# Two-layer transformer forward pass with attention mixers and gated feed-forward blocks

A Trainium2 kernel in Tile, and a series of changes to it. Each change is traced through the code, then its result is given.

The kernel runs 256 tokens through two layers, each a mixer followed by a gated feed-forward block. Weight chunks arrive by DMA as `raw`, are split into `whi` and `wlo` (three slots each), and feed TensorE matmuls into eight one-bank PSUM tiles, four tagged "acc" and four tagged "at". Many evacuations are Python generators stepped by `tick`, so the place of a `tick` fixes where their Scalar and Vector instructions stand in program order; data dependencies and semaphores follow from that order. `down` forms each half of the output columns from "plain" items plus six groups of "seven" products that save multiplications, and `done` and `added` evacuate the banks. `passage` then normalises the result and adds it to the residual `self.x`.

## The inputs

The reference program's inputs, by name, type and shape:

~~~text
x: float32 [1, 256, 2048]
l0_mix_pre: float32 [2048]
l0_w_in: float32 [2048, 4608]
l0_q_norm: float32 [128]
l0_k_norm: float32 [128]
l0_w_out: float32 [2048, 2048]
l0_mix_post: float32 [2048]
l0_ffn_pre: float32 [2048]
l0_w_up: float32 [2048, 11264]
l0_conv_w: float32 [3, 5632]
l0_conv_b: float32 [5632]
l0_w_down: float32 [5632, 2048]
l0_ffn_post: float32 [2048]
l1_mix_pre: float32 [2048]
l1_w_in: float32 [2048, 1088]
l1_q_a_norm: float32 [512]
l1_kv_a_norm: float32 [512]
l1_w_uq: float32 [512, 3072]
l1_w_ukv: float32 [512, 4096]
l1_w_out: float32 [2048, 2048]
l1_mix_post: float32 [2048]
l1_ffn_pre: float32 [2048]
l1_w_up: float32 [2048, 11264]
l1_conv_w: float32 [3, 5632]
l1_conv_b: float32 [5632]
l1_w_down: float32 [5632, 2048]
l1_ffn_post: float32 [2048]
~~~

## The kernel

This version passes the check below. Parts that the changes do not touch are left out, as marked.

~~~python
from collections import deque
from contextlib import ExitStack
import numpy as np
import concourse.bass as bass
import concourse.tile as tile
from concourse import mybir
F32 = mybir.dt.float32
F32R = mybir.dt.float32r
BF16 = mybir.dt.bfloat16
AF = mybir.ActivationFunctionType
ALU = mybir.AluOpType
AX = mybir.AxisListType
P = 128
T = 256
D = 2048
KD = D // P
DFF = 5632
KF = DFF // P
NFG = DFF // 512
HD = 128
EPS = 1e-6
NEG = -1e30
HOLD = 3
LAGS = 3, 2, 1
XM = 0, 1, 3, 2
ROWS = 31, 31
PAIRS = 6
LEAD = 5, 1
def down_order(h):
    plain = [("plain", p, o) for o in range(2) for p in range(PAIRS, KF // 2)]
    out, plain = plain[:LEAD[h]], deque(plain[LEAD[h]:])
    for p in range(PAIRS):
        for j in (0, None, None, 1, None, 2, 3, None):
            out.append(plain.popleft() if j is None else ("seven", p, j))
    return out + list(plain)
class Seven:
    def __init__(self, a, b):
        self.srcs, self.raw = (a, b), None
    def load(self, model):
        if self.raw is None:
            self.raw = []
            for src, tag in zip(self.srcs, "ab"):
                raw = model.room.tile([P, 1024], F32, tag=f"seven_{tag}", name=f"seven_{tag}", bufs=1)
                model.nc.sync.dma_start(out=raw, in_=src)
                self.raw.append(raw)
    def step(self, model, j):
        a, b = self.raw
        return (a, a, b, self.t2)[j] if j else a
    def sums(self, model):
        nc = model.nc
        a, b = self.raw
        self.t2 = model.room.tile([P, 512], F32, tag="seven_t", name="seven_t", bufs=1)
        a0, a1, b0, b1 = a[:, :512], a[:, 512:], b[:, :512], b[:, 512:]
        for out, x, y in ((a0, b0, a0), (self.t2, b1, a0), (a1, a1, self.t2), (b0, b1, b0)):
            nc.vector.tensor_tensor(out=out, in0=x, in1=y, op=ALU.subtract)
G_NAMES = ["l0_mix_pre", "l0_ffn_pre", "l1_mix_pre", "l1_ffn_pre",
           "l0_conv_w", "l0_conv_b", "l1_conv_w", "l1_conv_b"]
G_COLS = [16] * 4 + [3 * KF, KF] * 2
G_AT = {n: sum(G_COLS[:i]) for i, n in enumerate(G_NAMES)}
G_ALL = sum(G_COLS)
class Model:
    def __init__(self, ctx, tc, a, out):
        self.tc, self.nc, self.a, self.out = tc, tc.nc, a, out
        self.soon, self.bg, self.running = [], deque(), []
        self.held = deque()
        self.gate, self.lead, self.led = (), None, 8
        pool = lambda name, **k: ctx.enter_context(tc.tile_pool(name=name, **k))
        self.const = pool("const", bufs=1)
        self.act = pool("act", bufs=1)
        self.wp = pool("wp", bufs=1)
        self.small = pool("small", bufs=2)
        self.ps = pool("ps", bufs=4, space=bass.MemoryType.PSUM)
    def now(self, gen, after=()):
        self.soon.append((gen, tuple(after)))
        return gen
    def later(self, gen, after=()):
        self.bg.append((gen, tuple(after)))
        return gen
    def alive(self, gen):
        return gen in self.running or any(g is gen for g, _ in self.soon) or any(g is gen for g, _ in self.bg)
    def ready(self, after):
        return not any(self.alive(g) for g in after)
    def tick(self, width=4):
        for item in list(self.soon):
            if self.ready(item[1]) and next(item[0], StopIteration) is StopIteration:
                self.soon.remove(item)
        while self.bg and len(self.running) < width and self.ready(self.bg[0][1]):
            self.running.append(self.bg.popleft()[0])
        for g in list(self.running):
            if next(g, StopIteration) is StopIteration:
                self.running.remove(g)
    def finish(self, gen):
        while self.alive(gen):
            self.tick()
    def drain(self):
        while self.soon or self.bg or self.running:
            self.tick()
    def plan(self, chunks):
        self.chunks = list(chunks)
        self.at = 0
        self.made = {}
        self.loaded = {}
    def _load(self, i):
# ... lines 104 to 109 left out
        raw = self.wp.tile([P, 1024], F32, tag="raw", name="raw", bufs=4)
        self.nc.sync.dma_start(out=raw, in_=self.chunks[i])
        self.loaded[i] = raw
    def _split(self, i, parts=1):
# ... lines 114 to 120 left out
        hi = self.wp.tile([P, 1024], F32R, tag="whi", name="whi", bufs=3)
        lo = self.wp.tile([P, 1024], F32R, tag="wlo", name="wlo", bufs=3)
# ... lines 123 to 131 left out
        self.made[i] = (hi, lo)
    def behind(self, instructions):
        stack = ExitStack()
        for ins in instructions:
            stack.enter_context(self.tc.issue_after(ins.ins))
        return stack
    def weights(self, upto=None):
        i = self.at
        if upto is None:
            upto = i + (2 if self.lead else 3)
            self.follow()
        for j in range(i, upto):
            self._split(j)
        for j in range(upto, i + 6):
            self._load(j) if j < upto + 4 else None
        self.at += 1
        return self.made.pop(i)
    def follow(self):
        if self.lead and not next(self.lead, False):
            self.lead, self.gate = None, ()
    def psum(self, tag, dtype=F32):
        return self.ps.tile([P, 512], dtype, tag=tag, name="ps", bufs=4)
    def warm(self, n):
        ps = self.psum("acc")
        for _ in range(n):
            self.tc.keep_in_program_order(
                self.nc.tensor.matmul(ps[:, :T], self.zeros[:, :P], self.zeros, start=True, stop=True))
    def acc(self, n):
        while self.held and sum(k for _, k in self.held) + n > 4:
            self.finish(self.held.popleft()[0])
        return [self.psum("acc") for _ in range(n)]
    def evac(self, gen, n, after=()):
        self.now(gen, after)
        self.held.append((gen, n))
        return gen
    def mm3(self, ps, lh, ll, rh, rl, start, stop):
        mm = self.nc.tensor.matmul
        mm(ps, lh, rh, start=start, stop=False)
        mm(ps, lh, rl, start=False, stop=False)
        mm(ps, ll, rh, start=False, stop=stop)
    def proj_t(self, nk, x, tag, rows=0):
        mm = self.nc.tensor.matmul
        out = [self.psum(tag) for _ in range(4)]
        for c in range(nk // 2):
            hi, lo = self.weights()
            for i in range(4):
                s = [slice(kk * 512 + i * P, kk * 512 + (i + 1) * P) for kk in range(2)]
                order = (0, 1, 2, 3) if 4 * c + i < rows else (0, 2, 1, 3)
                for n in order:
                    part, kk = divmod(n, 2)
                    k = 2 * c + kk
                    if part == 0:
                        mm(out[i], hi[:, s[kk]], x(k), start=k == 0, stop=False)
                    else:
                        mm(out[i][:, :T], lo[:, s[kk]], x(k)[:, :T], start=False, stop=k == nk - 1)
            self.tick()
        return out
    def proj_tok(self, nk, x, order=None, before={}, hold=0):
        out = self.acc(2)
        order = order or list(range(nk))
        n = nk // 2
        def chunk(c, t, w):
            ts = slice(t * P, (t + 1) * P)
            for kk in range(2):
                k = 2 * c + kk
                s = slice(kk * 512, (kk + 1) * 512)
                xh, xl = x(order[k])
                self.mm3(out[t], xh[:, ts], xl[:, ts], w[0][:, s], w[1][:, s], k == 0, k == nk - 1)
        for c in range(n - hold):
            if c in before:
                before[c]()
            w = self.weights()
            for t in range(2):
                chunk(c, t, w)
            self.tick()
        if hold:
            last = self.at + hold
            ws = [self.weights(last) for _ in range(hold)]
            for t in range(2):
                for c in range(n - hold, n):
                    chunk(c, t, ws[c - n + hold])
        return out
    def proj_pair(self, x):
        ps, = self.acc(1)
        v = ps.rearrange("p (i t) -> p i t", i=2)
        hi, lo = self.weights()
# ... lines 218 to 224 left out
    def turn(self, out, x):
        self.tc.keep_in_program_order(self.nc.tensor.transpose(out, x, self.ident_r))
    def turn_whole(self, out, x):
        self.tc.keep_in_program_order(self.nc.tensor.transpose(out, x, self.ident))
    def joined(self, sp, out, ps):
        b = sp.tile([P, T], F32, tag="half", name="half", bufs=2)
        self.nc.scalar.copy(b, ps[:, T:])
        self.nc.vector.tensor_tensor(out=out, in0=ps[:, :T], in1=b, op=ALU.add)
        return out
    def col(self, tag, n=1, bufs=2):
        return self.small.tile([P, n], F32, tag=tag, name=tag, bufs=bufs)
    def heron(self, s, v, r):
        nc = self.nc
        nc.vector.tensor_tensor(out=r, in0=s, in1=s, op=ALU.mult)
        nc.vector.tensor_tensor(out=r, in0=r, in1=v, op=ALU.add)
        nc.vector.reciprocal(out=r, in_=r)
        nc.vector.scalar_tensor_tensor(out=r, in0=s, scalar=2.0, in1=r, op0=ALU.mult, op1=ALU.mult)
    def rstd_over(self, ss, r, n, dim):
# ... lines 243 to 245 left out
        out = self.small.tile([P, 2, n], F32, tag=f"rr{n}", name="rr", bufs=4)
# ... lines 247 to 256 left out
    def square_sums(self, acc, x):
        junk = self.small.tile([P, 512], BF16, tag="junk", name="junk", bufs=1)
        self.nc.scalar.activation(junk[:, :x.shape[-1]], x, AF.Square, accum_out=acc)
    def table(self, f, x):
        self.nc.scalar.activation(self.spare, x, f)
    def pre_norm(self, sp=None):
        nc = self.nc
        yield
        ss = self.small.tile([P, 2, 4], F32, tag="ss", name="ss", bufs=2)
        for c in range(4):
            while self.led <= 2 * c:
                yield
            for t in range(2):
                self.square_sums(ss[:, t, c:c + 1], self.x[c][:, t, :])
            yield
        tot, v, s = self.col("tot", 2), self.col("prev", 2), self.col("pres", 2)
        self.r = self.col("prer", 2)
        nc.vector.tensor_reduce(out=tot, in_=ss, op=ALU.add, axis=AX.X)
        nc.vector.tensor_scalar(out=v, in0=tot, scalar1=1.0 / D, scalar2=EPS, op0=ALU.mult, op1=ALU.add)
        nc.scalar.activation(s, v, AF.Sqrt)
        self.heron(s, v, self.r)
        yield
        if sp is not None:
            pb = self.psum("at")
            for t in range(2):
                nc.tensor.matmul(pb[:, t * P:(t + 1) * P], self.r[:, t:t + 1].broadcast_to([P, P]), self.ident,
                                 start=True, stop=True)
            self.rb = sp.tile([P, T], F32, tag="rb", name="rb", bufs=1)
            nc.vector.tensor_copy(self.rb, pb[:, :T])
    def gain(self, name, i=0):
        c = G_AT[name] + i
        return self.g[:, c:c + 1]
    def split(self, k, src, pre):
        nc = self.nc
        c, j = divmod(k, 4)
        if j == 0:
            self.xhl[c] = self.act.tile([P, 4, 2, T], F32R, tag=f"xm{XM[c]}", name=f"xhl{c}")
        xh, xl = self.xhl[c][:, j, 0, :], self.xhl[c][:, j, 1, :]
        return self.parted_by(xh, xl, src, self.gain(pre, k))
    def x_parts(self):
        x = self.xhl
        return lambda k: (x[k // 4][:, k % 4, 0, :], x[k // 4][:, k % 4, 1, :])
    def out_proj(self, nk, parts, post, pre, m3, order=None, before={}):
        nc = self.nc
        room, tag, bufs = m3
        ss = self.small.tile([P, 2, 4], F32, tag="ss", name="ss", bufs=2)
        m, gains = [], []
        def gain_row(c):
            gains.append(self.gain_row(post, c))
        def scaled(c, t):
            nc.vector.tensor_tensor(out=m[c][:, t, :], in0=ps[t], in1=gains[c], op=ALU.mult)
        gain_row(0)
        for c in range(3):
            gain_row(c + 1)
            ps = self.proj_tok(nk, parts, order, before if c == 0 else {})
            m.append(self.act.tile([P, 2, 512], F32, tag=f"xm{XM[c + 1]}", name=f"m{c}"))
            for t in range(2):
                self.square_sums(ss[:, t, c:c + 1], ps[t])
                scaled(c, t)
            if c == 1:
                self.table(AF.Sqrt, ss[:, 0, 1:2])
        part = self.three(ss)
        ps = self.proj_tok(nk, parts, order, hold=HOLD)
        m.append(room.tile([P, 2, 512], F32, tag=tag, name="m3", bufs=bufs))
        self.passage(m, part, lambda t: ps[t], lambda t: scaled(3, t), pre)
    def gain_row(self, post, c):
        gb = self.small.tile([P, 512], F32, tag="gb", name="gb", bufs=2)
        self.nc.sync.dma_start(out=gb, in_=self.a["post"][post:post + 1, 512 * c:512 * c + 512].broadcast_to([P, 512]))
        return gb
    def three(self, ss):
        part = self.col("part", 2)
        self.nc.vector.tensor_reduce(out=part, in_=ss[:, :, 0:3], op=ALU.add, axis=AX.X)
        self.nc.vector.tensor_scalar(out=part, in0=part, scalar1=1.0 / D, scalar2=EPS, op0=ALU.mult, op1=ALU.add)
        return part
    def passage(self, m, part, last_sum, scaled3, pre):
        nc = self.nc
        r = []
        def factor(t, sums):
            cols = self.col("post", 4)
            acc, s, v, u = (cols[:, n:n + 1] for n in range(4))
            r.append(self.col("postr"))
            self.square_sums(acc, sums)
            nc.scalar.activation(s, acc, AF.Sqrt, scale=1.0 / D, bias=part[:, t:t + 1])
            nc.vector.tensor_scalar(out=v, in0=acc, scalar1=1.0 / D, scalar2=part[:, t:t + 1],
                                    op0=ALU.mult, op1=ALU.add)
            nc.vector.scalar_tensor_tensor(out=u, in0=s, scalar=s, in1=v, op0=ALU.mult, op1=ALU.add)
            nc.vector.reciprocal(out=u, in_=u)
            return nc.vector.tensor_scalar(out=r[t], in0=s, scalar1=2.0, scalar2=u, op0=ALU.mult, op1=ALU.mult)
        def add(c, t, s):
            x = self.x[c][:, t, s]
            return nc.vector.scalar_tensor_tensor(out=x, in0=m[c][:, t, s], scalar=r[t], in1=x,
                                                  op0=ALU.mult, op1=ALU.add)
        full = slice(0, 512)
        factor(0, last_sum(0))
        if pre is None:
            scaled3(0)
            for t in range(2):
                if t:
                    factor(1, sums)
                    scaled3(1)
                for c in range(4):
                    if t == 0 and c == 2:
                        sums = last_sum(1)
                    add(c, t, full)
                    nc.sync.dma_start(out=self.out[:, t, 512 * c:512 * c + 512], in_=self.x[c][:, t, :])
            return
        tp = [None] * 8
        def turns(p, t):
            if t == 0:
                tp[p] = self.psum("at").rearrange("p (i t) -> p i t", i=2)
            for i in range(2):
                k = 2 * p + i
                nc.tensor.transpose(tp[p][:, i, t * P:(t + 1) * P],
                                    self.x[k // 4][:, t, (k % 4) * P:(k % 4 + 1) * P], self.ident)
        add(0, 0, full)
        add(1, 0, full)
        sums = last_sum(1)
        add(2, 0, full)
        self._split(self.at)
        turns(0, 0)
        turns(1, 0)
        factor(1, sums)
        self.warm(10)
        self.xhl = [None] * 4
        last = add(0, 1, slice(0, 256))
        def pair(p):
# ... lines 383 to 398 left out
            return gate
        def rest():
            for p in range(1, 8):
                with self.behind([last]):
                    pair(p)
                self.led = p + 1
                yield True
# ... lines 406 to 408 left out
    def attend(self, scores, sc, mask, v, v_gen, put, sp):
# ... lines 410 to 421 left out
        p = sp.tile([P, 2, T], F32, tag="p", name="p", bufs=self.p_bufs)
# ... lines 423 to 446 left out
        pT = sp.tile([P, 2, 2, T], F32R, tag="pT", name="pT", bufs=2)
# ... lines 448 to 464 left out
        nc.vector.tensor_tensor(out=l, in0=po, in1=h.bitcast(F32), op=ALU.subtract)
    def parted(self, hi, lo, x):
        self.nc.scalar.copy(hi, x)
        self.nc.vector.tensor_tensor(out=lo, in0=x, in1=hi.bitcast(F32), op=ALU.subtract)
    def parted_by(self, hi, lo, x, r):
        h = self.nc.scalar.activation(hi, x, AF.Copy, scale=r)
        return h, self.nc.vector.scalar_tensor_tensor(out=lo, in0=x, scalar=r, in1=hi.bitcast(F32),
                                                      op0=ALU.mult, op1=ALU.subtract)
    def mixed(self, sp):
        oh = [sp.tile([P, 4, T], F32R, name=f"oh{i}") for i in range(4)]
        ol = [sp.tile([P, 4, T], F32R, name=f"ol{i}") for i in range(4)]
        return lambda h: (oh[h // 4][:, h % 4, :], ol[h // 4][:, h % 4, :])
    def turned(self, sp, ps, n, block, tab, put, scale=None):
        nc = self.nc
        whole = []
        for t in range(2):
            x = ps[t][:, :n * P]
            y = sp.tile([P, 512], F32, tag="y", name="y", bufs=4)[:, :n * P]
            z = sp.tile([P, 512], F32, tag="z", name="z", bufs=1)[:, :n * P]
# ... lines 484 to 486 left out
            def times(out, a, b):
                if scale is not None and scale.__code__.co_argcount == 1:
                    nc.vector.scalar_tensor_tensor(out=out, in0=a, scalar=scale(t), in1=b,
                                                   op0=ALU.mult, op1=ALU.mult)
                else:
                    nc.vector.tensor_tensor(out=out, in0=a, in1=b, op=ALU.mult)
# ... lines 493 to 515 left out
    def first_x(self, sp):
        xt = []
        def load(p):
            xt.append(sp.tile([P, 2, T], F32, tag=f"k{p % 4}", name="xt", bufs=1))
            self.nc.sync.dma_start(out=xt[p], in_=self.a["xt"][:, 2 * p:2 * p + 2, :])
        def pair(p):
            for j in range(2):
                self.split(2 * p + j, xt[p][:, j, :], "l0_mix_pre")
        def rest():
            for p in range(1, 8):
                pair(p)
                if p + 3 < 8:
                    load(p + 3)
                yield True
# ... lines 530 to 535 left out
    def mixer0(self, pre):
        nc, tc, a = self.nc, self.tc, self.a
        with tc.tile_pool(name="mix0", bufs=1) as sp:
            self.first_x(sp)
            self.ident = self.const.tile([P, P], F32, name="ident")
            nc.scalar.dma_start(out=self.ident, in_=a["ident"])
            self.ident_r = self.const.tile([P, P], F32R, name="ident_r")
# ... lines 543 to 546 left out
            table = lambda tag, name: sp.tile([P, 2, 2, 1, P], F32, tag=tag, name=name, bufs=1)
            tabA, tabB = [], [table("tab0", "tabB0"), table("tab1", "tabB1")]
            vB = sp.tile([P, 2, 2, 256], F32R, name="vB")
            kB = sp.tile([P, 2, 2, T], F32R, name="kB")
            def first_loads():
                for _ in range(5):
                    yield
                for c in range(4):
                    self.x[c] = self.act.tile([P, 2, 512], F32, name=f"x{c}")
                    nc.sync.dma_start(out=self.x[c], in_=a["x"][c])
                    if c == 1:
                        raw = table("tab2", "tabraw")
                        nc.sync.dma_start(out=raw, in_=a["ropeB"])
                        z = sp.tile([P, 512], F32, tag="z", name="z", bufs=1)
# ... lines 561 to 578 left out
            def head_rstd(ps, n, factor, put):
                ss = self.small.tile([P, 2, n], F32, tag=f"hs{n}", name="hs", bufs=2)
# ... lines 581 to 595 left out
            def q_tiles():
                return [sp.tile([P, 2, T], F32R, tag=f"q{i}", name=f"q{i}", bufs=2) for i in range(4)]
            def evac_qB(ps, q, sc):
                yield from head_rstd(ps, 4, scale, sc)
                q += q_tiles()
                yield from self.turned(sp, ps, 4, 32, tabB[0], lambda i: q[i])
            def scores(q, k):
                def pairs(i):
                    bs = slice(i * P, (i + 1) * P)
                    return [(q[:, 0, bs], k[:, 0, :]), (q[:, 0, bs], k[:, 1, :]), (q[:, 1, bs], k[:, 0, :])]
                return pairs
            def headB(h, q, sc):
                kv = h // 4
                s = slice(kv * P, (kv + 1) * P)
                yield from self.attend(scores(q[h % 4], kB[:, kv]), sc[0][:, :, h % 4], None,
                                       lambda j: (vB[:, 0, j, s], vB[:, 1, j, s]), [kvB], o(8 + h), sp)
            def headA(h, q, k, v, v_gen, sc, mask):
                i = h % 4
                s = slice(i * P, (i + 1) * P)
                yield from self.attend(scores(q[i], k[i]), sc, mask[0], lambda j: (v[0][:, 0, j, s], v[0][:, 1, j, s]),
                                       v_gen, o(h), sp)
# ... lines 617 to 624 left out
            def evac_qA(ps, q, gi):
                if gi == 0:
                    mask.append(sp.tile([P, 2, T], F32, tag="tab1", name="mask", bufs=1))
# ... lines 628 to 631 left out
            def evac_kA(ps, k):
                k += [sp.tile([P, 2, T], F32R, tag=f"k{i}", name=f"k{i}", bufs=1) for i in range(4)]
                yield from self.turned(sp, ps, 4, 64, tabA[0], lambda i: k[i], lambda t: self.r[:, t:t + 1])
            def evac_vA(ps, v):
                v.append(sp.tile([P, 2, 2, 512], F32R, tag="v", name="v", bufs=1))
                for t in range(2):
                    self.parted_by(v[0][:, 0, t, :], v[0][:, 1, t, :], ps[t], self.r[:, t:t + 1])
                yield
            for gi in range(2):
                q, k, v = [], [], []
                qA = self.evac(evac_qA(self.proj_tok(KD, x), q, gi), 2, used[4 * gi:4 * gi + 4] + [qB])
                kA = self.evac(evac_kA(self.proj_tok(KD, x), k), 2, used[8:12] + [qA])
                v_gen = []
                heads = [self.later(headA(h, q, k, v, v_gen, scA, mask), (qA, kA)) for h in range(4 * gi, 4 * gi + 4)]
                v_gen.append(self.evac(evac_vA(self.proj_tok(KD, x), v), 2, used[8:12]))
                used += heads
            return self.out_proj(KD, o, 0, pre, (sp, "v", 1), list(range(8, 16)) + list(range(8)), {6: self.drain})
    def mixer1(self, pre):
        nc, tc, a = self.nc, self.tc, self.a
        with tc.tile_pool(name="mix1", bufs=1) as sp:
            x, xs = self.x_parts(), self.xhl
            o = self.mixed(sp)
            scale = 192 ** -0.5
            self.use, self.p_bufs = {"p": 0, "pT": 0}, 3
            tab = sp.tile([P, 2, 2, 1, 64], F32, name="tabC")
            nc.sync.dma_start(out=tab, in_=a["ropeC"])
            cq = sp.tile([P, 4, 2, T], F32R, name="cq")
            ckv = sp.tile([P, 4, 2, T], F32R, name="ckv")
            kr = sp.tile([P, 2, T], F32R, name="kr")
            nc.vector.memset(kr[64:, 1, :].bitcast(F32), 0.0)
            def latent(ps, row, out):
                g = sp.tile([P, 512], F32, tag="grow", name="grow", bufs=1)
                nc.sync.dma_start(out=g, in_=a["lat"][row:row + 1, :].broadcast_to([P, 512]))
                ss = self.small.tile([P, 2, 1], F32, tag="ls", name="ls", bufs=2)
                for t in range(2):
                    self.square_sums(ss[:, t, :], ps[t])
                rr = self.rstd_over(ss, self.r, 1, 512)
                whole = []
                for t in range(2):
                    y = sp.tile([P, 512], F32, tag="y", name="y", bufs=2)
                    nc.vector.scalar_tensor_tensor(out=y, in0=ps[t], scalar=rr[:, t, :], in1=g,
                                                   op0=ALU.mult, op1=ALU.mult)
                    whole.append(y)
                yield
                for k in range(0, 4, 2):
                    pt = self.psum("at").rearrange("p (i t) -> p i t", i=2)
                    for j in range(2):
                        for t in range(2):
                            self.turn_whole(pt[:, j, t * P:(t + 1) * P], whole[t][:, (k + j) * P:(k + j + 1) * P])
                    self.parted(out[:, k:k + 2, 0, :], out[:, k:k + 2, 1, :], pt)
            def rope(y, z, v, n):
                nc.vector.tensor_tensor(out=y, in0=v, in1=tab[:, :, 0].broadcast_to([P, 2, n, 64]), op=ALU.mult)
                for h in range(2):
                    d, f = slice(32 * h, 32 * h + 32), slice(32 - 32 * h, 64 - 32 * h)
                    nc.vector.tensor_tensor(out=z[:, :, :, d], in0=v[:, :, :, f],
                                            in1=tab[:, :, 1, :, d].broadcast_to([P, 2, n, 32]), op=ALU.mult)
                nc.vector.tensor_tensor(out=y, in0=y, in1=z, op=ALU.add)
            def rope_half(y, z, v, n, t):
                nc.vector.tensor_tensor(out=y, in0=v, in1=tab[:, t, 0].broadcast_to([P, n, 64]), op=ALU.mult)
                for h in range(2):
                    d, f = slice(32 * h, 32 * h + 32), slice(32 - 32 * h, 64 - 32 * h)
                    nc.vector.tensor_tensor(out=z[:, :, d], in0=v[:, :, f],
                                            in1=tab[:, t, 1, :, d].broadcast_to([P, n, 32]), op=ALU.mult)
                nc.vector.tensor_tensor(out=y, in0=y, in1=z, op=ALU.add)
            def room(tag, n):
                t = sp.tile([P, 512], F32, tag=tag, name=tag, bufs=2 if tag == "y" else 1)
                return t[:, :2 * n * 64].rearrange("p (t h f) -> p t h f", t=2, f=64)
            def proj_kr():
                ps, = self.acc(1)
                hi, lo = self.weights()
                for k in range(KD):
                    s = slice(k * 64, (k + 1) * 64)
                    xhl = xs[k // 4][:, k % 4].rearrange("p a t -> p (a t)")
                    nc.tensor.matmul(ps[:64], hi[:, s], xhl, start=k == 0, stop=False)
                    nc.tensor.matmul(ps[:64, :T], lo[:, s], xhl[:, :T], start=False, stop=k == KD - 1)
                self.tick()
                return ps
            def evac_kr(ps):
                k, y, z = (room(tag, 1) for tag in ("grow", "y", "z"))
                raw = sp.tile([P, 512], F32, tag="p", name="raw", bufs=self.p_bufs)[:64]
                nc.scalar.copy(raw[:, T:], ps[:64, T:])
                nc.vector.tensor_tensor(out=raw[:, :T], in0=ps[:64, :T], in1=raw[:, T:], op=ALU.add)
                yield
                v = self.psum("at")[:, :2 * 64].rearrange("p (t f) -> p t f", t=2)
                for t in range(2):
                    nc.tensor.transpose(v[:, t, :], raw[:, t * P:(t + 1) * P], self.ident[:64, :64])
                hl = sp.tile([P, 2, 512], F32R, tag="hl", name="hl", bufs=2)
                tok = hl[:, 0, :].rearrange("p (t a b f) -> p t a b f", t=2, a=2, b=2)
                for t in range(2):
                    nc.scalar.activation(k[:, t, 0, :], v[:, t, :], AF.Copy, scale=self.r[:, t:t + 1])
                rope(y, z, k, 1)
                for b in range(2):
# ... lines 724 to 726 left out
                for b in range(2):
                    for t in range(2):
                        self.turn(pt[:, b, t * P:(t + 1) * P], tok[:, t, b].rearrange("p b f -> p (b f)"))
                nc.scalar.copy(kr[:, 0, :], pt[:, 0, :].bitcast(F32))
                nc.scalar.copy(kr[0:64, 1, :], pt[0:64, 1, :].bitcast(F32))
            def evac_qr(ps, qr):
                tok = []
                for t in range(2):
                    y, z = (sp.tile([P, 512], F32, tag=tag, name=tag, bufs=2 if tag == "y" else 1).rearrange(
                        "p (h f) -> p h f", f=64) for tag in ("y", "z"))
                    tok.append(sp.tile([P, 8, 2, 64], F32R, tag="hl", name="hl", bufs=2))
# ... lines 738 to 740 left out
                for h in range(4):
                    if h % 2 == 0:
                        qr.append(sp.tile([P, 4, T], F32R, tag="qr", name="qr", bufs=3))
# ... lines 744 to 757 left out
            for p in range(8):
# ... lines 759 to 764 left out
                def evac_qk(w, src, qk=qk, p=p):
                    if not qk:
                        qk.append(self.act.tile([P, 2, 2, 2, T], F32R, tag=f"xm{p % 4}", name="qk"))
                    self.parted(qk[0][:, src, :, 0, :], qk[0][:, src, :, 1, :], w)
                    yield
                def evac_v(ps, v=v):
                    v.append(sp.tile([P, 2, 2, 512], F32R, tag="v", name="v", bufs=2))
                    for t in range(2):
                        self.parted(v[0][:, 0, t, :], v[0][:, 1, t, :], ps[t])
                    yield
                eq = self.evac(evac_qk(self.proj_pair(part(cq)), 0), 1, heads[-8:-6])
                if p == 0:
                    self.finish(evkv)
                ek = self.evac(evac_qk(self.proj_pair(part(ckv)), 1), 1, (eq,))
                def head(h, qk=qk, v=v, qr=qr, v_gen=v_gen):
                    i = h % 2
                    def scores(b):
                        bs = slice(b * P, (b + 1) * P)
                        qt, kt = qk[0][:, 0, i], qk[0][:, 1, i]
                        qrt = qr[h % 8 // 4][:, h % 4, bs]
                        return [(qt[:, 0, bs], kt[:, 0, :]), (qt[:, 0, bs], kt[:, 1, :]), (qt[:, 1, bs], kt[:, 0, :]),
                                (qrt, kr[:, 0, :]), (qrt, kr[:, 1, :])]
                    s = slice(h % 4 * P, h % 4 * P + P)
                    yield from self.attend(scores, scale, None, lambda j: (v[0][:, 0, j, s], v[0][:, 1, j, s]),
                                           v_gen, o(h), sp)
                new = [self.later(head(h), (evkr, evqr, eq, ek)) for h in (2 * p, 2 * p + 1)]
                if p % 2 == 0:
                    v_gen.append(self.evac(evac_v(self.proj_tok(4, part(ckv))), 2, heads[-8:-4]))
                heads += new
            return self.out_proj(KD, o, 2, pre, (sp, "v", 2), None, {6: self.drain})
    def ffn(self, layer, pre):
        nc, tc = self.nc, self.tc
        with tc.tile_pool(name=f"ffn{layer}", bufs=1) as sp:
            self.room = sp
            xs = self.xhl
            x = lambda k: xs[k // 4][:, k % 4].rearrange("p a t -> p (a t)")
            gh = [sp.tile([P, 4, T], F32R, name=f"gh{i}") for i in range(NFG)]
            gl = [sp.tile([P, 4, T], F32R, name=f"gl{i}") for i in range(NFG)]
            cw = lambda j, c: self.gain(f"l{layer}_conv_w", j * KF + c)
            norm = self.now(self.pre_norm(sp))
            for gi in range(NFG):
                pg = self.proj_t(KD, x, "acc", ROWS[layer] if gi == 0 else 0)
                self.finish(norm)
                act = []
                for i in range(4):
                    c = 4 * gi + i
                    g = self.joined(sp, sp.tile([P, T], F32, tag="g", name="g", bufs=2), pg[i])
                    y = sp.tile([P, T], F32, tag="yf", name="yf", bufs=4)
                    nc.vector.tensor_tensor(out=g, in0=g, in1=self.rb, op=ALU.mult)
                    nc.scalar.activation(y, g, AF.Identity, scale=cw(1, c), bias=self.gain(f"l{layer}_conv_b", c))
                    nc.vector.scalar_tensor_tensor(out=y[:, 1:], in0=g[:, :T - 1], scalar=cw(0, c), in1=y[:, 1:],
                                                   op0=ALU.mult, op1=ALU.add)
# ... lines 817 to 819 left out
                    act.append(y)
                pv = self.proj_t(KD, x, "at")
                for i in range(4):
                    u = self.joined(sp, sp.tile([P, T], F32, tag="u", name="u", bufs=2), pv[i])
                    nc.vector.tensor_tensor(out=u, in0=u, in1=self.rb, op=ALU.mult)
                    nc.vector.tensor_tensor(out=u, in0=u, in1=act[i], op=ALU.mult)
                    self.parted(gh[gi][:, i, :], gl[gi][:, i, :], u)
            self.down(gh, gl, 2 * layer + 1, pre)
    def down(self, gh, gl, post, pre):
        nc = self.nc
        add = lambda out, a, b, op=ALU.add: nc.vector.tensor_tensor(out=out, in0=a, in1=b, op=op)
        mm = nc.tensor.matmul
        ss = self.small.tile([P, 2, 4], F32, tag="ss", name="ss", bufs=2)
        seven, m, gains = [], [], []
        def sums():
            for i in range(PAIRS // 2):
                tmp = self.act.tile([P, 2, 1024], F32, tag="xm3", name="sums")
# ... lines 837 to 846 left out
                seven.append(self.act.tile([P, 2, 4, 2, P], F32R, tag=f"xm{i}", name=f"seven{i}"))
                self.parted(seven[i][:, :, :, 0, :], seven[i][:, :, :, 1, :], s)
                yield
        def tokens(k, t):
            return tuple(g[k // 4][:, k % 4, t * P:(t + 1) * P] for g in (gh, gl))
        def summed(p, n):
            return tuple(seven[p // 2][:, p % 2, n, i, :] for i in range(2))
        def operands(kind, p, j, t):
            if kind == "plain":
                return [(2 * j + t, lambda k=2 * p + i: tokens(k, t), i) for i in range(2)]
            if t:
                return []
            return [[(4, lambda: tokens(2 * p, 0), 0), (0, lambda: tokens(2 * p + 1, 0), 1)],
                    [(5, lambda: summed(p, 0), 0), (1, lambda: tokens(2 * p + 1, 1), 1)],
                    [(7, lambda: summed(p, 2), 0), (2, lambda: summed(p, 3), 1)],
                    [(6, lambda: summed(p, 1), 0)]][j]
        def added(h, at):
            p1, p5, p6, p7 = at
            x = m[h]
            nc.scalar.copy(x[:, 0, 0], p1)
            add(x[:, 1, 0], p6, x[:, 0, 0])
            yield
            add(x[:, 0, 1], p7, x[:, 1, 0])
            add(x[:, 1, 0], p5, x[:, 1, 0])
            yield
            add(x[:, 1, 1], p5, x[:, 0, 1])
            yield
        def total(h, o, t):
            x = m[h][:, o, t]
            add(x, banks[2 * o + t], x)
            return x
        def scaled(h, o, t):
            x = m[h][:, o, t]
            add(x, x, gains[2 * h + o], ALU.mult)
        def done(h, o, first=None):
            if first:
                yield from first
            for t in range(2):
                self.square_sums(ss[:, t, 2 * h + o:2 * h + o + 1], total(h, o, t))
                yield
                scaled(h, o, t)
                yield
        gains.append(self.gain_row(post, 0))
        self.now(sums())
        ended = None
        for h in range(2):
            items = down_order(h)
            units = [n for n, item in enumerate(items) if item[0] == "seven"]
            if h == 0:
                gains.append(self.gain_row(post, 1))
            n = len(items) - (HOLD if h else 0)
            todo = [(i, t) for i in range(n) for t in range(2)] + \
                [(i, t) for t in range(2) for i in range(n, len(items))]
# ... lines 900 to 904 left out
            used = deque(enumerate(used))
            banks = self.acc(4)
            def products(i, t, w):
                group = []
                while used and used[0][1][:2] == (i, t):
                    q, (_, _, b, x, blk) = used.popleft()
                    group.append((banks[b], *x(), slice(512 * blk, 512 * blk + 512), q == first[b], q == last[b]))
                for bank, xh, xl, c, start, _ in group:
                    mm(bank, xh, w[0][:, c], start=start, stop=False)
                    mm(bank, xl, w[0][:, c], start=False, stop=False)
                for bank, xh, _, c, _, stop in group:
                    mm(bank, xh, w[1][:, c], start=False, stop=stop)
            for i in range(n):
                if i == units[0]:
                    banks += [self.psum("at") for _ in range(4)]
                w = self.weights()
                while items[i][0] == "seven" and len(seven) <= items[i][1] // 2:
                    self.tick()
                for t in range(2):
                    products(i, t, w)
                self.tick()
                if i == units[-1]:
                    m.append(self.act.tile([P, 2, 2, 512], F32, tag="xm2" if h else "xm3", name=f"m{h}"))
                    if h:
                        gains.append(self.gain_row(post, 3))
                    ended = self.now(done(h, 0, added(h, banks[4:])))
            if h == 0:
                self.finish(ended)
                gains.append(self.gain_row(post, 2))
                ended = self.now(done(0, 1))
                self.finish(ended)
                self.table(AF.Sqrt, ss[:, 0, 1:2])
        self.finish(ended)
        part = self.three(ss)
        ws = [self.weights(self.at + HOLD - j) for j in range(HOLD)]
        for t in range(2):
            for j in range(HOLD):
                products(n + j, t, ws[j])
        self.passage([x[:, o] for x in m for o in range(2)], part, lambda t: total(1, 1, t),
                     lambda t: scaled(1, 1, t), pre)
    def run(self):
        nc, a = self.nc, self.a
        self.plan(self.all_chunks())
        self.x, self.xhl = [None] * 4, [None] * 4
        self.g = self.const.tile([P, G_ALL], F32, name="gains")
        nc.scalar.dma_start(out=self.g, in_=a["gains"])
        one = self.small.tile([P, 2], F32, name="one", bufs=1)
        self.eps, self.spare = one[:, 0:1], one[:, 1:2]
        nc.vector.memset(self.eps, EPS)
        self.table(AF.Sqrt, self.eps)
        self.zeros = self.const.tile([P, T], BF16, name="zeros")
        nc.vector.memset(self.zeros, 0.0)
        self.warm(24)
        self.mixer0("l0_ffn_pre")
        self.ffn(0, "l1_mix_pre")
        self.mixer1("l1_ffn_pre")
        self.ffn(1, None)
        assert self.at == len(self.chunks)
    def all_chunks(self):
        a = self.a
        groups = lambda w, gs: [w[g, c] for g in gs for c in range(w.shape[1])]
        out = groups(a["w_in0"], [8, 6, 7, 0, 2, 4, 1, 3, 5])
        out += [a["w_out0"][g, c] for g in range(4) for c in (4, 5, 6, 7, 0, 1, 2, 3)]
        def down(w):
            items = []
            for h in range(2):
                pairs = [Seven(w[2 * h, p], w[2 * h + 1, p]) for p in range(PAIRS)]
                items += [w[2 * h + j, p] if kind == "plain" else (pairs[p], j) for kind, p, j in down_order(h)]
            return items
        ffn = lambda l: groups(a[f"w_up{l}"], [g for j in range(NFG) for g in (j, NFG + j)]) + \
            down(a[f"w_down{l}"])
        out += ffn(0)
        out += groups(a["w_in1"], [0, 1]) + [a["w_kr"]]
        for p in range(8):
            out += groups(a["w_qr"], [p // 4]) if p % 4 == 0 else []
            out += [a["w_qn"][p], a["w_kn"][p]]
            out += groups(a["w_v"], [p // 2]) if p % 2 == 0 else []
        out += groups(a["w_out1"], range(4))
        out += ffn(1)
        return out
def _tiled(w, n=512):
    k, m = w.shape
    b = 1024 // n
    w = w.reshape(k // (b * P), b, P, m // n, n).transpose(3, 0, 2, 1, 4)
    return np.ascontiguousarray(w).reshape(m // n, k // (b * P), P, 1024)
def _rope(pos, dim):
    inv = np.float32(10000.0) ** (-np.arange(0, dim, 2, dtype=np.float32) / np.float32(dim))
    ang = pos.astype(np.float32)[:, None] * inv.astype(np.float32)[None, :]
    c, s = np.cos(ang).astype(np.float32), np.sin(ang).astype(np.float32)
    return np.stack([np.concatenate([c, c], axis=1), np.concatenate([-s, s], axis=1)], axis=1)
# ... lines 995 to 1004 left out
def kernel(**inp):
# ... lines 1006 to 1031 left out
    aps = {k[3:]: nc.dram_tensor(k, v.shape, mybir.dt.from_np(v.dtype), kind="ExternalInput").ap()
           for k, v in arr.items()}
    out = nc.dram_tensor("out_x", (2, P, D), F32, kind="ExternalOutput").ap().rearrange("t p f -> p t f")
# ... lines 1035 to 1039 left out
~~~

## The check

Each version is built for the chip and then run in the instruction-level simulator with its race detector on. The run must end, and the outputs must be finite and agree with the reference within bounds. A version can fail by a data race (a PSUM bank conflict among them), a semaphore race, a deadlock, NaN or inf, wrong values, a read of memory that it has not written, or a refusal by the build. The simulator fills memory that was never written with NaN and refuses most reads of bytes that still belong to an earlier tile. Tile gives a tile its slot at its first write; tiles of one tag take their slots in the order in which the code first writes them, while other ready work may be reordered; a deadlock over slots is found when the kernel is built.

## Change 1, to the kernel above

~~~diff
--- before.py
+++ after.py
@@ -803,7 +803,7 @@
             cw = lambda j, c: self.gain(f"l{layer}_conv_w", j * KF + c)
             norm = self.now(self.pre_norm(sp))
             for gi in range(NFG):
-                pg = self.proj_t(KD, x, "acc", ROWS[layer] if gi == 0 else 0)
+                pg = self.proj_t(KD, x, "acc")
                 self.finish(norm)
                 act = []
                 for i in range(4):
~~~

The change drops the `ROWS` argument from the `pg` call, so every `proj_t` call in `ffn` uses the order `(0, 2, 1, 3)`. Two things are to be checked: whether each `out[i]` still gets its `start` matmul first and its `stop` matmul last, and whether every `x(k)` of the first group is written in program order before the matmuls that read it.

In chunk `c`, `n` runs through 0, 2, 1, 3, which `divmod(n, 2)` turns into hi of `k = 2c`, lo of `2c`, hi of `2c + 1`, lo of `2c + 1`. `start=k == 0` is true only at `c = 0`, `n = 0`, the first item in either order. `stop=k == nk - 1` stands in the lo branch and is true only at `k = 15`, which is `c = 7`, `n = 3`, the last item. The start matmul writes all 512 columns of a whole 2 KiB bank, so the lo product into `out[i][:, :T]` accumulates. The four `out` tiles are separate banks. The terms are the same; only the order of fp32 additions moves.

Both orders read exactly `x(2c)` and `x(2c + 1)` in chunk `c`. All sixteen matmuls of the chunk stand between `self.weights()`, which calls `follow()`, and `self.tick()`, and nothing that writes `xhl` is traced among them. Every write therefore keeps its place ahead of its chunk's readers. With `rows` at 31 the item `4 * c + i = 31` already used this order, and groups 1 to 10 used it throughout.

Verdict: it passes the check.

Result: the version passed the check.

## Change 2, to the kernel above

~~~diff
--- before.py
+++ after.py
@@ -658,7 +658,6 @@
             cq = sp.tile([P, 4, 2, T], F32R, name="cq")
             ckv = sp.tile([P, 4, 2, T], F32R, name="ckv")
             kr = sp.tile([P, 2, T], F32R, name="kr")
-            nc.vector.memset(kr[64:, 1, :].bitcast(F32), 0.0)
             def latent(ps, row, out):
                 g = sp.tile([P, 512], F32, tag="grow", name="grow", bufs=1)
                 nc.sync.dma_start(out=g, in_=a["lat"][row:row + 1, :].broadcast_to([P, 512]))
@@ -710,7 +709,9 @@
                 k, y, z = (room(tag, 1) for tag in ("grow", "y", "z"))
                 raw = sp.tile([P, 512], F32, tag="p", name="raw", bufs=self.p_bufs)[:64]
                 nc.scalar.copy(raw[:, T:], ps[:64, T:])
-                nc.vector.tensor_tensor(out=raw[:, :T], in0=ps[:64, :T], in1=raw[:, T:], op=ALU.add)
+                whole = nc.vector.tensor_tensor(out=raw[:, :T], in0=ps[:64, :T], in1=raw[:, T:], op=ALU.add)
+                with self.behind([whole]):
+                    nc.vector.memset(kr[64:, 1, :].bitcast(F32), 0.0)
                 yield
                 v = self.psum("at")[:, :2 * 64].rearrange("p (t f) -> p t f", t=2)
                 for t in range(2):
~~~

The change moves the zeroing of `kr[64:, 1, :]` from the start of `mixer1` into `evac_kr`, queued behind the addition `whole`. Two things are to be checked: whether the zeros are written before any `scores` matmul reads `kr[:, 1, :]`, and whether the later first write of `kr` and the edge from `whole` leave no circular wait over slots or engine order.

The memset stands in `evac_kr` before its first `yield`. The copies `nc.scalar.copy(kr[:, 0, :], ...)` and `nc.scalar.copy(kr[0:64, 1, :], ...)` stand at the end of the same generator. `scores` reads `kr[:, 0, :]` as well as `kr[:, 1, :]`, and each head is registered with `evkr` in its `after` tuple. Whatever is traced after those copies is traced after the memset too, so the tracked dependency makes the matmuls wait for it. Partitions 64 to 127 come from the memset and 0 to 63 from the copy, so all 128 rows of `kr[:, 1, :]` are written.

`kr` is one tile under its own name in a pool with `bufs=1`, made once per call, so no other tile of its tag waits for its slot. `whole` needs `ps`, and `raw` from tag "p"; neither reads `kr`, and the `attend` calls that do come after the copies. `whole` and the memset are both Vector instructions, and the memset directly follows `whole` in the trace, so the edge points the way program order does. Nothing leads from `kr` back to `whole`, and no circle closes.

Verdict: it passes the check.

Result: the version passed the check.

## Change 3, on top of change 2

~~~diff
--- before.py
+++ after.py
@@ -23,12 +23,13 @@
 HOLD = 3
 LAGS = 3, 2, 1
 XM = 0, 1, 3, 2
-ROWS = 31, 31
 PAIRS = 6
 LEAD = 5, 1
+AFTER = 2
 def down_order(h):
     plain = [("plain", p, o) for o in range(2) for p in range(PAIRS, KF // 2)]
     out, plain = plain[:LEAD[h]], deque(plain[LEAD[h]:])
+    spare = plain.popleft() if h else None
     for p in range(PAIRS):
         for j in (0, None, None, 1, None, 2, 3, None):
             out.append(plain.popleft() if j is None else ("seven", p, j))
@@ -328,7 +329,7 @@
         self.nc.vector.tensor_reduce(out=part, in_=ss[:, :, 0:3], op=ALU.add, axis=AX.X)
         self.nc.vector.tensor_scalar(out=part, in0=part, scalar1=1.0 / D, scalar2=EPS, op0=ALU.mult, op1=ALU.add)
         return part
-    def passage(self, m, part, last_sum, scaled3, pre):
+    def passage(self, m, part, last_sum, scaled3, pre, early=False):
         nc = self.nc
         r = []
         def factor(t, sums):
@@ -336,18 +337,20 @@
             acc, s, v, u = (cols[:, n:n + 1] for n in range(4))
             r.append(self.col("postr"))
             self.square_sums(acc, sums)
-            nc.scalar.activation(s, acc, AF.Sqrt, scale=1.0 / D, bias=part[:, t:t + 1])
+            root = nc.scalar.activation(s, acc, AF.Sqrt, scale=1.0 / D, bias=part[:, t:t + 1])
             nc.vector.tensor_scalar(out=v, in0=acc, scalar1=1.0 / D, scalar2=part[:, t:t + 1],
                                     op0=ALU.mult, op1=ALU.add)
             nc.vector.scalar_tensor_tensor(out=u, in0=s, scalar=s, in1=v, op0=ALU.mult, op1=ALU.add)
             nc.vector.reciprocal(out=u, in_=u)
-            return nc.vector.tensor_scalar(out=r[t], in0=s, scalar1=2.0, scalar2=u, op0=ALU.mult, op1=ALU.mult)
+            return root, nc.vector.tensor_scalar(out=r[t], in0=s, scalar1=2.0, scalar2=u, op0=ALU.mult, op1=ALU.mult)
         def add(c, t, s):
             x = self.x[c][:, t, s]
             return nc.vector.scalar_tensor_tensor(out=x, in0=m[c][:, t, s], scalar=r[t], in1=x,
                                                   op0=ALU.mult, op1=ALU.add)
         full = slice(0, 512)
-        factor(0, last_sum(0))
+        steps = factor(0, last_sum(0))
+        if early:
+            self.gate = steps
         if pre is None:
             scaled3(0)
             for t in range(2):
@@ -804,7 +807,7 @@
             cw = lambda j, c: self.gain(f"l{layer}_conv_w", j * KF + c)
             norm = self.now(self.pre_norm(sp))
             for gi in range(NFG):
-                pg = self.proj_t(KD, x, "acc", ROWS[layer] if gi == 0 else 0)
+                pg = self.proj_t(KD, x, "acc")
                 self.finish(norm)
                 act = []
                 for i in range(4):
@@ -879,6 +882,8 @@
         def scaled(h, o, t):
             x = m[h][:, o, t]
             add(x, x, gains[2 * h + o], ALU.mult)
+        def scaled_last(t):
+            add(m[1][:, 1, t], banks[2 + t], gains[3], ALU.mult)
         def done(h, o, first=None):
             if first:
                 yield from first
@@ -911,14 +916,19 @@
                     q, (_, _, b, x, blk) = used.popleft()
                     group.append((banks[b], *x(), slice(512 * blk, 512 * blk + 512), q == first[b], q == last[b]))
                 for bank, xh, xl, c, start, _ in group:
-                    mm(bank, xh, w[0][:, c], start=start, stop=False)
-                    mm(bank, xl, w[0][:, c], start=False, stop=False)
+                    mm(bank, xh, w[0][:, c], start=start, stop=False, skip_group_check=h == 1)
+                    mm(bank, xl, w[0][:, c], start=False, stop=False, skip_group_check=h == 1)
                 for bank, xh, _, c, _, stop in group:
-                    mm(bank, xh, w[1][:, c], start=False, stop=stop)
+                    mm(bank, xh, w[1][:, c], start=False, stop=stop, skip_group_check=h == 1)
             for i in range(n):
                 if i == units[0]:
                     banks += [self.psum("at") for _ in range(4)]
                 w = self.weights()
+                if h and i == units[-1] + 1 + AFTER:
+                    self.finish(ended)
+                    for t in range(2):
+                        add(banks[2 + t], banks[2 + t], m[1][:, 1, t])
+                    ended = self.now(done(1, 0))
                 while items[i][0] == "seven" and len(seven) <= items[i][1] // 2:
                     self.tick()
                 for t in range(2):
@@ -928,7 +938,7 @@
                     m.append(self.act.tile([P, 2, 2, 512], F32, tag="xm2" if h else "xm3", name=f"m{h}"))
                     if h:
                         gains.append(self.gain_row(post, 3))
-                    ended = self.now(done(h, 0, added(h, banks[4:])))
+                    ended = self.now(added(1, banks[4:]) if h else done(0, 0, added(0, banks[4:])))
             if h == 0:
                 self.finish(ended)
                 gains.append(self.gain_row(post, 2))
@@ -941,8 +951,7 @@
         for t in range(2):
             for j in range(HOLD):
                 products(n + j, t, ws[j])
-        self.passage([x[:, o] for x in m for o in range(2)], part, lambda t: total(1, 1, t),
-                     lambda t: scaled(1, 1, t), pre)
+        self.passage([x[:, o] for x in m for o in range(2)], part, lambda t: banks[2 + t], scaled_last, pre, True)
     def run(self):
         nc, a = self.nc, self.a
         self.plan(self.all_chunks())
~~~

The change reworks the second half of `down` around `AFTER` and `spare`, folds `m[1][:, 1, t]` into `banks[2 + t]`, and gates on `factor` when `early` is set. Two things are to be checked: whether later matmuls into `banks[2 + t]` accumulate onto the Vector-written sums, and whether `down_order(1)` still returns every plain item that the output needs.

The start matmul of each of `banks[2]` and `banks[3]` comes well before index 47, the value of `units[-1]`, and sets the written bits of all 512 columns. At `i == 50`, `self.finish(ended)` completes `added`, and `add(banks[2 + t], banks[2 + t], m[1][:, 1, t])` writes fp32 sums. The PSUM page states that a Vector write leaves the bits alone, so the later products, issued with `start=False`, add onto those sums. This place holds.

In `down_order(1)`, `plain` starts with 32 items and `LEAD[1]` takes the first. `spare = plain.popleft() if h else None` removes the next, `("plain", 7, 0)`. The six groups take 24 more and `return out + list(plain)` adds the last 6. That makes 31 plain items, and no line puts `spare` back.

`all_chunks` builds its list from the same function, so the chunk `w[2, 7]` is never planned and the count asserted in `run` still agrees. `banks[0]` and `banks[1]` lack the products of `tokens(14, t)` and `tokens(15, t)`. Output columns 1024 to 1535 lose 256 of the 5632 hidden features for every token in both layers, so the values are wrong.

Verdict: it gives wrong values.

Result: the version gave wrong values.

~~~text
output 0 (1, 256, 2048): relative error 6.478e-01 (under 2e-2 is asked for); farthest at (0, 79, 292): -79.12680053710938 for 47.110591888427734
~~~
